# A change to a kernel

A Trainium2 kernel in raw Bass. Each change is traced through the code before it is run; then its result is given, and at the end why.

## The inputs

From the reference program:

~~~python
D_MODEL = 1024
BATCH = 1
SEQ = 256
DEPTH = 2
DEC_BATCH = 8
DEC_SEQ = 1
PAST_LEN = 1024
PAGE_SIZE = 128
N_META = 16
N_EVEN = (DEPTH + 1) // 2
N_ODD = DEPTH // 2
CHUNK = 128
RET_HEADS = 4
RET_DK = 64
RET_DV = 128
S5_WIDTH = 512
S5_GROUP = 16
S5_GROUPS = S5_WIDTH // S5_GROUP
S5_STATE = 64
RWKV_HEAD = 64
RWKV_WIDTH = 512
RWKV_HEADS = RWKV_WIDTH // RWKV_HEAD
LORA_W = 64
LORA_A = 64
LORA_G = 128
RWKV_PROJ = 3 * RWKV_WIDTH + LORA_W + LORA_A + LORA_G
RWKV_GN_EPS = 64e-5
MLA_HEADS = 8
Q_LORA = 384
KV_LORA = 256
QK_NOPE = 64
QK_ROPE = 32
V_HEAD = 64
MLA_WIDTH = MLA_HEADS * V_HEAD
MLA_SCALE = (QK_NOPE + QK_ROPE) ** -0.5
ROPE_THETA = 10000.0
N_EGROUPS = 4
E_PER_GROUP = 4
N_EXPERTS = N_EGROUPS * E_PER_GROUP
FINE_TOPK = 2
D_EXPERT = 256
DN_ALPHA = (2 * DEPTH) ** 0.25
DN_BETA = (8 * DEPTH) ** -0.25
EVEN_IN = 2 * RET_HEADS * RET_DK + 2 * RET_HEADS * RET_DV + S5_WIDTH
EVEN_OUT = RET_HEADS * RET_DV + S5_WIDTH
ODD_OUT = RWKV_WIDTH + MLA_WIDTH
~~~

The reference program's inputs, by name, type and shape:

~~~text
x_prompt: float32 [1, 256, 1024]
x_sample: float32 [8, 1, 1024]
state_ret: float32 [1, 8, 4, 64, 128]
state_s5_re: float32 [1, 8, 32, 64]
state_s5_im: float32 [1, 8, 32, 64]
state_wkv: float32 [1, 8, 8, 64, 64]
state_shift: float32 [1, 8, 1792]
cache_kv: float32 [80, 1, 128, 256]
cache_krope: float32 [80, 1, 128, 32]
page_table: int32 [8, 8]
meta_tokens: float32 [16, 1024]
ev_w_in: float32 [1, 1024, 2048]
ret_gn_g: float32 [1, 512]
ret_gn_b: float32 [1, 512]
s5_a_re: float32 [1, 32, 64]
s5_a_im: float32 [1, 32, 64]
s5_log_dt: float32 [1, 32]
s5_b_re: float32 [1, 32, 64, 16]
s5_b_im: float32 [1, 32, 64, 16]
s5_c_re: float32 [1, 32, 16, 64]
s5_c_im: float32 [1, 32, 16, 64]
s5_d: float32 [1, 512]
s5_w_glu: float32 [1, 512, 512]
s5_b_glu: float32 [1, 512]
ev_w_out: float32 [1, 1024, 1024]
od_w_in: float32 [1, 1024, 2464]
rwkv_mu: float32 [1, 1792]
rwkv_w0: float32 [1, 512]
rwkv_w2: float32 [1, 64, 512]
rwkv_a0: float32 [1, 512]
rwkv_a2: float32 [1, 64, 512]
rwkv_g2: float32 [1, 128, 512]
rwkv_k_k: float32 [1, 512]
rwkv_k_a: float32 [1, 512]
rwkv_r_k: float32 [1, 8, 64]
rwkv_gn_g: float32 [1, 512]
rwkv_gn_b: float32 [1, 512]
mla_q_norm: float32 [1, 384]
mla_w_qb: float32 [1, 384, 768]
mla_kv_norm: float32 [1, 256]
mla_w_uk: float32 [1, 256, 8, 64]
mla_w_uv: float32 [1, 256, 8, 64]
od_w_out: float32 [1, 1024, 1024]
ln1_g: float32 [2, 1024]
ln1_b: float32 [2, 1024]
ln2_g: float32 [2, 1024]
ln2_b: float32 [2, 1024]
moe_w_coarse: float32 [2, 1024, 4]
moe_b_coarse: float32 [2, 4]
moe_w_fine: float32 [2, 4, 1024, 4]
moe_b_fine: float32 [2, 4, 4]
moe_w_gate: float32 [2, 16, 1024, 256]
moe_w_up: float32 [2, 16, 1024, 256]
moe_w_down: float32 [2, 16, 256, 1024]
~~~

## The kernel

This version passes the check below. Parts that the changes do not touch are left out, as marked.

~~~python
import math
from contextlib import ExitStack
import numpy as np
import concourse.bass as bass
from concourse import mybir
F32 = mybir.dt.float32
I32 = mybir.dt.int32
ALU = mybir.AluOpType
ACT = mybir.ActivationFunctionType
AX = mybir.AxisListType
P = 128
D = 1024
# ... lines 13 to 15 left out
NT = NPR + NB
# ... lines 17 to 21 left out
RH, RDK, RDV = 4, 64, 128
SG_N, SC_N, SP_N = 32, 16, 64
GP = SG_N // 2
CL = 8
# ... lines 26 to 29 left out
WH, WD = 8, 64
# ... lines 31 to 35 left out
MH, NOPE, ROPE, VH = 8, 64, 32, 64
QL, KVL = 384, 256
# ... lines 38 to 131 left out
class Steps:
    def __init__(self, eng, own):
        self.eng, self.own, self.n = eng, own, {}
    def mark(self, ins, sem):
        ins.then_inc(sem, 1)
        self.n[sem.name] = self.n.get(sem.name, 0) + 1
    def do(self, ins, sem=None):
        sem = self.own if sem is None else sem
        self.mark(ins, sem)
        self.eng.wait_ge(sem, self.n[sem.name])
# ... lines 142 to 147 left out
def program(nc, a, outs):
    sems = {}
    with ExitStack() as ctx:
        def sb(name, shape, dt=F32):
            return ctx.enter_context(nc.sbuf_tensor(name, shape, dt))
        def sem(name):
            return ctx.enter_context(nc.semaphore(name))
        def ev(name):
            if name not in sems:
                sems[name] = sem(name)
            return sems[name]
# ... lines 159 to 168 left out
        v_full, v_free, a_full, a_free = sem("v_full"), sem("v_free"), sem("a_full"), sem("a_free")
        w_in = [sem(f"w_in{i}") for i in range(NSLOT)]
        dve_step, act_step, pool_step = sem("dve_step"), sem("act_step"), sem("pool_step")
        def dram(name, shape):
            return nc.dram_tensor(name, shape, F32, kind="Internal").ap()
        u_dram, y_dram = dram("u_tok_dram", [NT, 512]), dram("y_tok_dram", [NT, 512])
        srow_dram = dram("srow_dram", [NB, 1024])
        def cst(name):
            o, w = COFF[name]
            return CST[:, o:o + w]
# ... lines 179 to 181 left out
        def part(o, *dims):
            n = int(np.prod(dims))
            assert o + n <= SCRATCH, (o, dims)
            v = S[:, o:o + n]
            if len(dims) == 1:
                return v
            names = "abcd"[:len(dims)]
            return v.rearrange("p (" + " ".join(names) + ") -> p " + " ".join(names), **dict(zip(names[1:], dims[1:])))
# ... lines 190 to 196 left out
        eps = {1e-5: cst("eps")[:, 0:1], 64e-5: cst("eps")[:, 1:2], 1e-6: cst("eps")[:, 2:3]}
        QK, GATE, VF, UF = (part(o, 4, NT) for o in (M_QK, M_GATE, M_VF, M_UF))
# ... lines 199 to 226 left out
        OT, OSQ, OSD = part(M_R3, 4, NT), part(M_R3 + 1120, 4, NT), part(M_R3 + 2240, 4, NT)
# ... lines 228 to 265 left out
        s5_loads = [
            (A_RE, a["s5_a_re"][0].rearrange("(g two) s -> g (two s)", two=2)),
            (A_IM, a["s5_a_im"][0].rearrange("(g two) s -> g (two s)", two=2)),
            (LDT, a["s5_log_dt"].rearrange("l (g two) -> (l g) two", two=2)),
        ]
        for j, n in enumerate(("s5_b_re", "s5_b_im")):
            s5_loads.append((BRAW[:, j], a[n][0].rearrange("(g two) s c -> (two s) g c", two=2)))
        for j, n in enumerate(("s5_c_re", "s5_c_im")):
            for t in range(2):
                for two in range(2):
                    s5_loads.append((CN[:, j, t, two * SP_N:(two + 1) * SP_N],
                                     a[n][0].rearrange("(t g two) c s -> t two g c s", t=2, two=2)[t, two]))
        router_loads = []
        for l in range(2):
# ... lines 280 to 282 left out
            router_loads.append((RB[:, l, 0:4], a["moe_b_coarse"][l:l + 1, :].to_broadcast([P, 4])))
            router_loads.append((RB[:, l, 4:20], a["moe_b_fine"][l:l + 1].rearrange("l g e -> l (g e)").to_broadcast([P, 16])))
# ... lines 285 to 310 left out
            fills[S_ODO + j] = [(SLOT_view(SLOT, S_ODO + j, KD, 256), a["od_w_out"][0].rearrange("(k p) c -> p k c", p=P)[:, :, 256 * j:256 * j + 256])]
        def landed(n):
            return sum(16 * len(fills[m]) for m in range(n % NSLOT, n + 1, NSLOT))
# ... lines 314 to 319 stand in the diff
        XR, XK, XV = XM[:, 0:4], XM[:, 4:8], XM[:, 8:12]
        DIF = part(9520, RT_N, NT)
        SW, AS, KK = (part(9520 + 1120 * i, 4, NT) for i in range(3))
        TW, GX = part(12880, NT), part(13160, NT)
        GG, K2, CS, RTF, ATF, KTF, BTF, KLF, BLF, BON = (part(13440 + 1120 * i, 4, NT) for i in range(10))
        YW = CS
        E1, E2, E3 = (part(1120 * i, 4, NT) for i in range(3))
# ... lines 327 to 331 left out
        WKS = resv(0, 32, WD)
        SV5, SVV = part(30272, 5, WD), part(30592, 32)
        SAS, SYS = part(30624, 32), part(30656, 32)
        NTM, TM_, TTM, XX = (part(25664 + 1024 * i, 2, 4, P) for i in range(4))
        ST = part(29760, 2, 4, WD)
        AKT, RBT, RKT = (part(1024 * i, 2, 4, P) for i in range(3))
# ... lines 338 to 347 stand in the diff
        KRR, RT1, RT2 = part(6160, NT), part(6440, NT), part(6720, NT)
        Q96, K96 = part(18432, MH, NT), part(20672, MH, NT)
# ... lines 350 to 371 left out
        def odd_pe(pe, V, A, close, until, slot, used, to_fm, project, fm_sums, out_and_moe):
# ... lines 373 to 407 left out
            pe.wait_ge(ev("wkv_in"), 1)
            n_st = 0
            for tt, (c0, r) in enumerate(PT):
# ... lines 411 to 424 left out
                for par in range(2):
                    pe.wait_ge(ev("t_init"), 2 * tt + par + 1)
# ... lines 427 to 459 left out
                for h in range(WH):
                    ins = pe.matmul(heads(b, r)[64 * (h % 2):64 * (h % 2) + 64, h // 2, :], TA[:r, WD * h:WD * h + WD], RBT[:r, h % 2, h // 2, 0:r], start=True, stop=True)
# ... lines 462 to 465 left out
                for c in range(nch):
                    b = V.claim()
                    k = slice(WC * c, WC * c + rc)
                    for h in range(WH):
                        o, hs = slice(64 * (h % 2), 64 * (h % 2) + 64), slice(WD * h, WD * h + WD)
                        pe.matmul(b[o, WD * (h // 2):WD * (h // 2) + WD], TA[k, hs], BLK[k, hs], start=True, stop=True)
                        q = b[o, 256 + WD * (h // 2):256 + WD * (h // 2) + WD]
                        pe.matmul(q, BLK[k, hs], TV[k, hs], start=True, stop=False)
                        ins = pe.matmul(q, KLK[k, hs], VTK[k, hs], start=False, stop=True)
# ... lines 475 to 477 left out
                for h in range(WH):
                    o, hs = slice(64 * (h % 2), 64 * (h % 2) + 64), slice(WD * h, WD * h + WD)
                    q = heads(by, r)[o, h // 2, :]
                    pe.matmul(q, TV[:r, hs], RBT[:r, h % 2, h // 2, 0:r], start=(h < 2), stop=False, skip_group_check=True)
                    pe.matmul(q, VTK[:r, hs], RKT[:r, h % 2, h // 2, 0:r], start=False, stop=True, skip_group_check=True)
                until("gc")
                for c in range(nch):
# ... lines 485 to 489 left out
                    for h in range(WH):
                        o = slice(64 * (h % 2), 64 * (h % 2) + 64)
                        ins = pe.matmul(b[o, WD * (h // 2):WD * (h // 2) + WD], GTM[o, c, h // 2, :], ST[o, n_st % 2, h // 2, :], start=True, stop=True)
                    close(V, ins, "state")
                    for h in range(WH):
                        o = slice(64 * (h % 2), 64 * (h % 2) + 64)
# ... lines 496 to 501 left out
            for hp in range(4):
                ins = pe.transpose(b[0:WD, P * hp:P * hp + P], ST[:, n_st % 2, hp, :], ident)
# ... lines 504 to 506 left out
            for m in range(4):
                ins = pe.transpose(b[:, NB * m:NB * m + NB], YR8[0:NB, P * m:P * m + P], ident[:NB, :NB])
            close(V, ins, "yw_smp")
# ... lines 510 to 517 stand in the diff
            ukv = S_UKV
            uk, uv = SLOT_view(SLOT, ukv, 2, 512), SLOT_view(SLOT, ukv, 2, 512, 1024)
            slot(S_QB)
# ... lines 521 to 529 left out
            for h in range(MH):
# ... lines 531 to 538 left out
            for h in range(MH):
                until(f"q{h}")
                b = V.claim()
                close(V, pe.matmul(b[0:96, 0:NT], cst("perm32")[0:96, 0:96], Q96[0:96, h, :], start=True, stop=True), f"qr{h}")
            pe.wait_ge(ev("cnf_ready"), 1)
            for h in range(MH):
# ... lines 545 to 631 left out
            for q in range(NB // 2):
                b = V.claim()
                for sm in (2 * q, 2 * q + 1):
                    o, f = b[0:MH, KVL * (sm % 2):KVL * (sm % 2) + KVL], slice(MH * sm, MH * sm + MH)
# ... lines 636 to 641 left out
            for k in range(2):
                for sm in range(NB):
                    ins = pe.transpose(b[:, 64 * k + MH * sm:64 * k + MH * sm + MH], O8[0:MH, sm, P * k:P * k + P], ident[:MH, :MH])
# ... lines 645 to 647 left out
            for h in range(MH):
                o = slice(64 * (h % 2), 64 * (h % 2) + 64)
                for k in range(2):
                    ins = pe.matmul(b[o, NB * (h // 2):NB * (h // 2) + NB], uv[:, k, VH * h:VH * h + VH], OLT[:, k, h:64:MH], start=(k == 0), stop=(k == 1))
            close(V, ins, "yd_smp")
            used(ukv, V)
            until(f"yd{MH - 1}")
            out_and_moe(1, S_ODO)
            pe.wait_ge(ev("ln_done"), 4)
            for t, (c0, r) in enumerate(TT):
                for h in range(2):
                    b = V.claim()
# ... lines 660 to 666 stand in the diff
                b = V.take()
                s.do(dve.tensor_copy(SHO[0:NB + 1, P * q:P * q + P * n], b[0:NB + 1, 0:P * n]), v_free)
            s.mark(sub(DIF[:, :, 1:NPR], PR[:, :, 0:NPR - 1], PR[:, :, 1:NPR]), dve_step)
            s.mark(dve.tensor_scalar(DIF[:, :, 0], PR[:, :, 0], -1.0, None, ALU.mult), dve_step)
            b = V.take()
            s.do(sub(DIF[:, :, NPR:NT], b[:, 0:RT_N * NB].rearrange("p (m b) -> p m b", m=RT_N), PR[:, :, NPR:NT]), v_free)
            dve.wait_ge(dve_step, s.n["dve_step"])
            s.do(mul(DIF, DIF, bc(vec("rwkv_mu", 0, RT_N), [P, RT_N, NT], 2)))
            s.do(add(XM, DIF, PR), ev("xm_ready"))
            v4 = lambda name, w=NT: bc(vec(name, 0, 4), [P, 4, w], 2)
            until("as")
            s.do(mul(KK, XK, v4("rwkv_k_k")))
            s.do(mul(E1, KK, KK), ev("kk_sq_in"))
            s.do(dve.tensor_scalar(E3, AS, -1.0, None, ALU.add))
            s.do(mul(E3, E3, v4("rwkv_k_a")))
            s.do(dve.scalar_tensor_tensor(K2, E3, 1.0, XK, ALU.add, ALU.mult))
            for m in range(4):
                ins = dve.tensor_tensor_scan(CS[:, m, 0:NPR], cst("scan"), SW[:, m, 0:NPR], 0.0, ALU.mult, ALU.add)
                s.do(ins, ev("cs_ready") if m == 3 else None)
            s.do(sub(ATF[:, :, 0:NPR], CS[:, :, 0:NPR], SW[:, :, 0:NPR]))
            nf = NPR // WC
            chunks = lambda v: v[:, :, 0:nf * WC].rearrange("p m (c l) -> p m c l", l=WC)
            s.do(sub(chunks(KLF), chunks(CS), chunks(CS)[:, :, :, WC - 1:WC].to_broadcast([P, 4, nf, WC])))
            s.do(sub(KLF[:, :, nf * WC:NPR], CS[:, :, nf * WC:NPR], CS[:, :, NPR - 1:NPR].to_broadcast([P, 4, NPR - nf * WC])), ev("exp_in"))
            until("kk_sq")
            s.do(dve.tensor_scalar(E2, E2, 1e-12, None, ALU.max))
            s.do(dve.reciprocal(E2, E2))
            s.do(mul(KK, KK, E2))
            s.do(mul(E1, XR, v4("rwkv_r_k")))
            s.do(mul(E1, E1, K2), ev("bonus_in"))
            s.do(mul(BTF, KK, AS))
            cols = slice(NPR, NT)
            s.mark(dve.tensor_scalar(SMP[:, 0], KK[:, :, cols], -1.0, None, ALU.mult), dve_step)
# ... lines 700 to 704 left out
            for m in range(4):
                b = V.take()
                s.do(mul(BON[:, m, :], b[:, 0:NT], XV[:, m, :]), v_free)
            pc_ = slice(0, NPR)
            s.do(mul(RTF[:, :, pc_], RTF[:, :, pc_], XR[:, :, pc_]))
            s.do(dve.scalar_tensor_tensor(ATF[:, :, pc_], ATF[:, :, pc_], -1.0, KK[:, :, pc_], ALU.mult, ALU.mult))
# ... lines 711 to 713 left out
            s.do(mul(KTF[:, :, pc_], K2[:, :, pc_], KTF[:, :, pc_]), ev("wkv_in"))
            dve.wait_ge(ev("stores"), 16 * 8)
# ... lines 716 to 720 left out
            for tt, (c0, r) in enumerate(PT):
                for dst in (ATK, BLK, KLK, VTK):
                    empty(dst[:r, :], 512, r)
                def heads(b, n):
                    return b[:n, 0:4 * n].rearrange("p (h x) -> p h x", h=4)
                def mk(name):
                    return bc(cst(name)[:r, 0:r], [r, 4, r], 1)
                for par in range(2):
# ... lines 729 to 733 left out
                    for dst, name in ((AKT, "strictT"), (RBT, "inclT"), (RKT, "inclT")):
                        b = V.take()
                        s.do(mul(m_(dst), heads(b, r), mk(name)), v_free)
# ... lines 737 to 755 left out
                for c in range(nch):
                    s.do(mul(GTM[:, c], bc(cst("id64"), [P, 4, WD], 1), bc(PL[:, :, 4 * tt + c], [P, 4, WD], 2)))
                    b = V.take()
                    s.do(dve.tensor_copy(CCM[:, c], b[:, 256:512].rearrange("p (h x) -> p h x", h=4)))
                    s.do(add(GTM[:, c], GTM[:, c], b[:, 0:256].rearrange("p (h x) -> p h x", h=4)), v_free)
                for c in range(nch):
                    b = V.take()
# ... lines 763 to 789 stand in the diff
            for m in range(3):
                s.do(dve.scalar_tensor_tensor(QAN[:, m, :], QA[:, m, :], vec("mla_q_norm", m), MSD[:, 0], ALU.mult, ALU.mult), ev("qan_ready") if m == 2 else None)
            until("kv_var")
# ... lines 793 to 798 stand in the diff
            s.do(add(KRR, RT1, RT2), ev("krr_ready"))
            for q in range(4):
                b = V.take()
                s.do(dve.tensor_copy(WUKT[0:64, 2 * q:2 * q + 2, :], b[0:64, :].rearrange("p (h c) -> p h c", h=2)), v_free)
            ro = slice(64, 96)
            for h in range(MH):
                b = V.take()
                s.do(mul(RT2[ro], b[ro, 0:NT], cst("sinr")[ro]))
                s.do(mul(RT1[ro], Q96[ro, h, :], cst("cosr")[ro]))
                s.do(add(Q96[ro, h, :], RT1[ro], RT2[ro]), v_free)
            s.do(dve.tensor_copy(K96[ro], bc(KRR[ro], [32, MH, NT], 1)), ev("k96_rope"))
            for t, (c0, r) in enumerate(TT):
# ... lines 811 to 817 stand in the diff
            b = V.take()
            s.do(dve.memset(QLP[0:96], 0.0))
            s.do(dve.tensor_copy(QLF[0:96, 0:2, :], b[0:96, 0:128].rearrange("p (k f) -> p k f", k=2)))
# ... lines 821 to 824 left out
            def take_scores(h):
                for t, (c0, r) in enumerate(PT):
                    b = V.take()
                    if c0:
                        s.do(dve.tensor_scalar(SCM[:r, h % 2, t, 0:c0], b[:r, 0:c0], SCALE, None, ALU.mult))
                    s.do(dve.scalar_tensor_tensor(SCM[:r, h % 2, t, c0:c0 + r], b[:r, c0:c0 + r], SCALE, cst("causal")[:r, 0:r], ALU.mult, ALU.add), v_free)
# ... lines 831 to 844 stand in the diff
                for half in range(2):
                    b = V.take()
                    o = SCS[0:64, 512 * half:512 * half + 512]
                    s.do(dve.tensor_copy(o, b[0:64, :]) if h == 0 else add(o, o, b[0:64, :]), v_free)
            b = V.take()
            s.do(add(SCS[0:64, PAST:PAST + NB], b[0:64, 0:NB], cst("curmask")[0:64, :]), v_free)
            s.do(dve.tensor_reduce(STS[0:64, 0:1], SCS[0:64, :], AX.X, ALU.max, negate=True))
            s.do(dve.tensor_scalar(STS[0:64, 0:1], STS[0:64, 0:1], SCALE, None, ALU.mult), ev("ss_ready"))
            dve.wait_ge(ev("ps_exp"), 1)
            s.do(dve.reciprocal(STS[0:64, 2:3], STS[0:64, 1:2]))
            s.do(dve.tensor_scalar(SCS[0:64, :], SCS[0:64, :], STS[0:64, 2:3], None, ALU.mult), ev("ps_ready"))
# ... lines 856 to 859 left out
            for q in range(NB // 2):
                b = V.take()
                s.do(dve.tensor_copy(O8[0:MH, 2 * q:2 * q + 2, :], b[0:MH, :].rearrange("p (s c) -> p s c", s=2)), v_free)
# ... lines 863 to 867 left out
            s.do(dve.tensor_copy(STS[:, 3:4], MIXS1[:, 0, NPR:NPR + 1]), ev("mix_ready"))
            out_and_moe(1)
# ... lines 870 to 872 left out
        def odd_act(act, A, s, empty, std, moe):
            for m in range(RT_N):
                empty(PR[:, m, :], NT)
            for m in range(3):
                empty(QA[:, m, :], NT)
# ... lines 878 to 883 left out
            for m in range(4):
                empty(SW[:, m, :], NT, ACT.Sigmoid, bias=vec("rwkv_w0", m))
            for m in range(4):
                empty(AS[:, m, :], NT, ACT.Sigmoid, bias=vec("rwkv_a0", m))
            for m in range(4):
                empty(GG[:, m, :], NT)
            for m in range(4):
                empty(E2[:, m, :], NT, ACT.Sqrt)
            act.wait_ge(ev("exp_in"), 1)
            act.activation(ATF[:, :, 0:NPR], ATF[:, :, 0:NPR], ACT.Exp, scale=-DECAY).then_inc(ev("exps"), 1)
            act.activation(KLF[:, :, 0:NPR], KLF[:, :, 0:NPR], ACT.Exp, scale=DECAY).then_inc(ev("exps"), 1)
            act.activation(RTF[:, :, 0:NPR], CS[:, :, 0:NPR], ACT.Exp, scale=-DECAY).then_inc(ev("exps"), 1)
            act.activation(KTF[:, :, 0:NPR], CS[:, :, 0:NPR], ACT.Exp, scale=DECAY).then_inc(ev("exps"), 1)
            act.activation(PL[:, :, 0:8], CS[:, :, WC - 1:8 * WC:WC], ACT.Exp, scale=-DECAY)
            act.activation(PL[:, :, 8], CS[:, :, NPR - 1], ACT.Exp, scale=-DECAY).then_inc(ev("exps"), 1)
            act.activation(SMP[:, 1], SW[:, :, NPR:NT], ACT.Exp, scale=-DECAY).then_inc(ev("exps"), 1)
# ... lines 900 to 907 stand in the diff
            for h in range(MH):
                empty(K96[0:64, h, :], NT, rows=64)
            def exps(h):
                for t, (c0, r) in enumerate(PT):
                    act.wait_ge(ev("s_ready"), 3 * h + t + 1)
                    p = SCM[:r, h % 2, t, 0:c0 + r]
                    act.activation(p, p, ACT.Exp, bias=STAT[:r, h % 2, t, 0:1], accum_out=STAT[:r, h % 2, t, 1:2]).then_inc(ev("p_exp"), 1)
            exps(0)
            for h in range(MH):
                if h < MH - 1:
                    exps(h + 1)
                for half in range(2):
                    if h:
                        act.wait_ge(*kt_read[h - 1, half])
                    for k in range(3):
                        empty(KT3[half][k][0:96, :], 512, rows=96)
                b = A.take()
                o = 64 * (h % 2)
                act.activation(MIXS1[o:o + 64, h // 2, 0:NPR], b[o:o + 64, 0:NPR], ACT.Copy).then_inc(a_free, 1)
            act.wait_ge(ev("ss_ready"), 1)
# ... lines 928 to 933 stand in the diff
            pool.wait_ge(ev("ln_done"), 2)
            pool.dma_start(WKS, a["state_wkv"][0].rearrange("b h (two i) j -> (b h two) i j", two=2)).then_inc(ev("smp2_in"), 16)
            pool.wait_ge(*mark["srow2"])
            pool.dma_start(srow2_dram, SROW2[0:NB, :]).then_inc(ev("srow2_out"), 16)
            pool.wait_ge(ev("srow2_out"), 16)
            for q in range(5):
# ... lines 940 to 950 stand in the diff
                    page = pool.value_load(PTAB[0:1, i:i + 1], min_val=0, max_val=a["cache_krope"].shape[0] - 1)
                    pool.dma_start(CK[:, sm, pg, 256:288], a["cache_krope"][bass.ds(page, 1), 0].rearrange("o p c -> p (o c)")).then_inc(ev(f"cache_krope_in{sm}"), 16)
        def odd_sp(sp, store, fill, over_capacity_sp):
            for n in range(S_OD + NSLOT, S_ODO):
                fill(n)
# ... lines 956 to 965 stand in the diff
            for t, (c0, r) in enumerate(PT):
                store(outs[12][0, 0, c0:c0 + r, :], CT9[:r, t, 0:256])
                store(outs[14][0, 0, c0:c0 + r, :], CT9[:r, t, 256:288])
            sp.wait_ge(*mark["cs8"])
# ... lines 970 to 975 stand in the diff
                    page = sp.value_load(PTAB[0:1, i:i + 1], min_val=0, max_val=a["cache_kv"].shape[0] - 1)
                    sp.dma_start(CK[:, sm, pg, 0:256], a["cache_kv"][bass.ds(page, 1), 0].rearrange("o p c -> p (o c)")).then_inc(ev(f"cache_kv_in{sm}"), 16)
# ... lines 978 to 982 left out
            store(outs[0][0, 0:P - NM, :], YOUT[NM:P, 0, :])
            store(outs[0][0, P - NM:2 * P - NM, :], YOUT[:, 1, :])
            store(outs[0][0, 2 * P - NM:SEQ, :], YOUT[0:NM, 2, :])
            store(outs[1].rearrange("b s d -> (b s) d"), YOUT[NM:NM + NB, 2, :])
        @block.tensor
        def _(pe):
# ... lines 989 to 999 left out
            def to_fm(src, name, r_of=TT, tiles=4):
                for m in range(tiles):
                    b = V.claim()
                    for t, (c0, r) in enumerate(r_of):
                        ins = pe.transpose(b[:, c0:c0 + r], src[:r, t, P * m:P * m + P], ident[:r, :r])
                    close(V, ins, name)
            def project(n, m2, width, src, kt, ring, name, cols=None):
                b = ring.claim()
                w = SLOT_view(SLOT, n, kt, width)
                for k in range(kt):
                    ins = pe.matmul(b[:, 0:NT], w[:, k, P * m2:P * m2 + P], src[:, k, :], start=(k == 0), stop=(k == kt - 1))
# ... lines 1011 to 1123 left out
            for h in range(2):
                b = V.claim()
                for m in range(4):
                    src = QK if h == 0 else VF
# ... lines 1128 to 1151 left out
            def fm_sums(src, kmat, tiles, together, name, ready, ring=V):
                if ready:
                    pe.wait_ge(ev(ready), fm_sums.n.setdefault(ready, 0) + 1)
                    fm_sums.n[ready] += 1
                for m in range(tiles):
                    if m == 0 or not together:
                        b = ring.claim()
                    ins = pe.matmul(b[:, 0:NT], kmat, src[:, m, :], start=(m == 0 or not together), stop=(m == tiles - 1 or not together))
                    if m == tiles - 1 or not together:
                        close(ring, ins, name)
# ... lines 1162 to 1166 left out
            def over_capacity_pe(l):
                pe.wait_ge(ev("over_known"), l + 1)
                over = pe.value_load(OVER[0:1, l:l + 1], min_val=0, max_val=1)
                with pe.If(over > 0):
# ... lines 1171 to 1175 left out
                    with pe.Fori(0, NE) as e:
# ... lines 1177 to 1183 left out
                        pe.matmul(banks[6][:, 0:NT], cst("ones")[0:NE, :], XROW[0:NE, :], start=True, stop=True).then_inc(ev(f"x_full{l}"), 1)
# ... lines 1185 to 1191 left out
            def out_and_moe(l, s_out):
                mixr, mixs = ((MIXR, MIXS), (MIXR1, MIXS1))[l]
                pe.wait_ge(ev("mix_ready"), 2 * (l + 1))
                for j in range(4):
                    slot(s_out + j)
                    w = SLOT_view(SLOT, s_out + j, KD, 256)
                    for m2 in range(2):
                        b = V.claim()
                        for k in range(KD):
                            src = mixr[:, k, :] if k < 4 else mixs[:, k - 4, :]
# ... lines 1202 to 1286 left out
                def group(i, last):
# ... lines 1288 to 1296 left out
                    if not last:
# ... lines 1298 to 1314 left out
                fm_sums(RES, cst("ones"), KD, True, "ln_mean", None)
                fm_sums(LSQ, cst("ones"), KD, True, "ln_var", "ln_sq", A)
            out_and_moe(0, S_EVO)
            odd_pe(pe, V, A, close, until, slot, used, to_fm, project, fm_sums, out_and_moe)
        @block.vector
        def _(dve):
# ... lines 1321 to 1324 left out
            def empty(dst, width=None, rows=P):
                b = V.take()
                src = b[:rows, 0:width or int(np.prod(dst.shape[1:]))]
                s.do(dve.tensor_copy(dst, src if len(dst.shape) == 2 else src.rearrange("p (a b) -> p a b", a=dst.shape[1])), v_free)
            def mul(o, x, y):
                return dve.tensor_tensor(o, x, y, ALU.mult)
            def add(o, x, y):
# ... lines 1332 to 1339 stand in the diff
            b = V.take()
            s.do(dve.tensor_copy(CTT.rearrange("p j g c -> p (j g c)"), b[:, 0:512]), v_free)
            dve.wait_ge(ev("s5_in"), 16 * len(s5_loads))
# ... lines 1343 to 1345 left out
            dt = bc(row[2][:, 4:6], [GP, 2, SP_N], 2)
# ... lines 1347 to 1350 left out
            s.do(dve.tensor_scalar(t2, t1, 1.0 / (2 * math.pi), None, ALU.mult))
# ... lines 1352 to 1354 left out
            for c in (c1, c2, 2 * math.pi - c1 - c2):
                s.do(dve.scalar_tensor_tensor(t1, t2, -c, t1, ALU.mult, ALU.add))
            PI = 3.1415925
            s.do(dve.tensor_scalar(t2, t1, math.pi / 2, None, ALU.add))
            s.do(dve.tensor_scalar(t3, t2, PI, -2 * math.pi, ALU.is_gt, ALU.mult))
# ... lines 1360 to 1376 left out
            s.do(sub(t0, t0, t1))
# ... lines 1378 to 1386 left out
            def cmul(ore, oim, xr, xi, yr, yi, last=None, q1=q1, q2=q2):
                n, sh = int(np.prod(xr.shape[1:])), xr.shape
# ... lines 1389 to 1405 left out
            sh = [P, GP, CL + 1, SC_N]
# ... lines 1407 to 1417 left out
            for m in range(4):
                scale = RDK ** -0.5 if m < 2 else 1.0
# ... lines 1420 to 1439 left out
            ar = bc(PW[:, 0, CL, :], [P, 2, GP], 1)
            ai = bc(PW[:, 1, CL, :], [P, 2, GP], 1)
            q1, q2 = part(M_BB + 512, 256), part(M_BB + 768, 256)
            w1, w2 = q1[:, 0:2 * GP].rearrange("p (j g) -> p j g", j=2), q2[:, 0:2 * GP].rearrange("p (j g) -> p j g", j=2)
            for c in range(NCH):
# ... lines 1445 to 1448 left out
                s.mark(sub(nxt[:, 0], w1[:, 0], w2[:, 1]), dve_step)
                s.do(add(nxt[:, 1], w1[:, 1], w2[:, 0]))
            h0 = [HS[:, j, :, NCH:HCOL].rearrange("p g b -> p b g") for j in range(2)]
            ab = [bc(SV[:, j, :], [P, NB, GP], 1) for j in range(2)]
# ... lines 1453 to 1457 left out
            for m in range(4):
                b = V.take()
                s.do(dve.scalar_tensor_tensor(YF[:, m, :], UF[:, m, :], vec("s5_d", m), b[:, 0:NT], ALU.mult, ALU.add), v_free)
            until("glu")
            s.do(mul(MIXS, ZF, YF), ev("mix_ready"))
# ... lines 1463 to 1468 left out
            kd = cst("kdec").rearrange("p (t h) -> p t h", t=3)
            for t, (c0, r) in enumerate(PT):
                ins = mul(KDT[:r, t, :].rearrange("p (h d) -> p h d", h=RH), KTOK[:r, t, :].rearrange("p (h d) -> p h d", h=RH),
                          bc(kd[:r, t, :], [r, RH, RDK], 2))
                s.do(ins, ev("kdec_ready") if t == 2 else None)
            msk = cst("retmask").rearrange("p (h x) -> p h x", h=RH)
# ... lines 1475 to 1479 left out
            s.do(mul(TOUT, bc(KS, [P, 16, RDV], 2), bc(VS, [P, 16, RDV], 1)))
            s.do(dve.scalar_tensor_tensor(RETS, RETS, cst("gam"), TOUT, ALU.mult, ALU.add), ev("rets_ready"))
            s.do(mul(TOUT, RETS, bc(QS, [P, 16, RDV], 2)))
            s.do(dve.tensor_reduce(PARTO, TOUT.rearrange("p d v -> p v d"), AX.X, ALU.add), ev("parto_ready"))
            b = V.take()
# ... lines 1485 to 1502 stand in the diff
                b = V.take()
                s.do(dve.scalar_tensor_tensor(RES[:, :, :], bc(b[:, 0:NT], [P, KD, NT], 1), -1.0 / D, RES[:, :, :], ALU.mult, ALU.add), v_free)
# ... lines 1505 to 1508 left out
                s.do(mul(RES[:, :, :], RES[:, :, :], bc(LSD, [P, KD, NT], 1)))
                for m in range(KD):
                    ins = dve.tensor_scalar(XT[:, m, :], RES[:, m, :], vec(g, KD * l + m), vec(bias, KD * l + m), ALU.mult, ALU.add)
                    s.do(ins, ev("ln_done") if m == KD - 1 else None)
            layer_norm.n = 0
            def out_and_moe(l):
                for m in range(KD):
                    b = V.take()
                    s.do(dve.scalar_tensor_tensor(RES[:, m, :], XT[:, m, :], ALPHA, b[:, 0:NT], ALU.mult, ALU.add), v_free)
                layer_norm("ln1_g", "ln1_b", l, f"ln1_{l}")
                s.do(dve.tensor_scalar(RES[:, :, :], XT[:, :, :], ALPHA, None, ALU.mult))
# ... lines 1520 to 1526 left out
                rank = bc(cst("rank"), [P, 3, 4], 1)
                b4 = lambda v: v.to_broadcast([P, 3, 4])
# ... lines 1529 to 1532 left out
                def first_max(x, onehot, mx, tmp, tmp1, sem=None):
                    s.do(dve.tensor_reduce(mx, x, AX.X, ALU.max))
                    s.do(dve.tensor_tensor(tmp, x, b4(mx), ALU.is_equal))
                    s.do(mul(tmp, tmp, rank))
                    s.do(dve.tensor_reduce(tmp1, tmp, AX.X, ALU.max))
                    s.do(dve.tensor_tensor(onehot, tmp, b4(tmp1), ALU.is_equal), sem)
                lc = LG[:, :, 0:4]
                first_max(lc, R[0], r1[0], R[1], r1[1], ev("group_ready"))
                s.do(sub(R[2], lc, b4(r1[0])), ev("lc_shift"))
                dve.wait_ge(ev("lc_exp"), 2 * l + 1)
                s.do(dve.tensor_reduce(r1[2], R[2], AX.X, ALU.add))
# ... lines 1544 to 1547 left out
                s.do(dve.tensor_reduce(PLACE, POS, AX.X, ALU.add))
                s.do(dve.tensor_reduce(CNT[:, 0:1], CNT, AX.X, ALU.max))
                s.do(dve.tensor_scalar(OVER[:, l:l + 1], CNT[:, 0:1], CAP + 0.5, None, ALU.is_gt), ev("over_known"))
                for g in range(NG):
                    for t in range(3):
                        ins = dve.tensor_scalar(DSP[:, t, g, :], cst("iota"), PLACE[:, t:t + 1], R[0][:, t, g:g + 1], ALU.is_equal, ALU.mult)
# ... lines 1554 to 1576 left out
                def at(v, g):
# ... lines 1578 to 1583 left out
                def down_taken(e, i):
                    for h in range(2):
                        b = V.take()
                        y = at(YG, i)[:, 512 * h:512 * h + 512]
                        s.do(dve.tensor_copy(y, b[:, :]) if e == 0 else add(y, y, b[:, :]), v_free)
                def group(i, last):
# ... lines 1590 to 1596 left out
                    if not last:
                        pack_taken()
                    down_taken(3, i)
                free0, h0 = s.n["v_free"], s.n.get("h_ready", 0)
# ... lines 1601 to 1611 left out
                with dve.If(over > 0):
# ... lines 1613 to 1616 left out
                    dve.tensor_tensor(R[4], R[4], bc(PLACE, t34, 2), ALU.mult).then_inc(mine, 1)
                    dve.wait_ge(mine, 2)
                    mul(g4(XC), bc(R[0], [P, 3, 4, 4], 3), bc(R[4], [P, 3, 4, 4], 2)).then_inc(ev(f"x_comb{l}"), 1)
# ... lines 1620 to 1622 left out
                    with dve.Fori(0, NE) as e:
                        mul(XROW[0:NE, :], XCT[0:NE, :], ident[0:NE, bass.ds(e, 1)].to_broadcast([NE, NT])).then_inc(ev(f"x_row{l}"), 1)
# ... lines 1625 to 1633 left out
                            ins = add(RES[:, m, :], RES[:, m, :], banks[m][:, 0:NT])
                        ins.then_inc(mine, 1)
                        dve.wait_ge(mine, e * 2 + 4)
# ... lines 1637 to 1643 stand in the diff
            s = Steps(act, act_step)
            for dst, src in x_loads:
                act.dma_start(dst, src).then_inc(ev("x_in"), 16)
            for dst, src in s5_loads:
                act.dma_start(dst, src).then_inc(ev("s5_in"), 16)
            for dst, src in vec_loads:
                act.dma_start(dst, src).then_inc(ev("vec_in"), 16)
            def empty(dst, width, f=ACT.Copy, rows=P, **kw):
                b = A.take()
                return act.activation(dst, b[:rows, 0:width], f, **kw).then_inc(a_free, 1)
# ... lines 1654 to 1679 left out
            for q in range(8):
                b = A.take()
                act.activation(Y[0:HCOL, :, P * (q // 2):P * (q // 2) + P].rearrange("p t (g two c) -> p two g t c", two=2, c=SC_N)[:, q % 2],
# ... lines 1683 to 1686 left out
            for m in range(4):
                empty(YF[:, m, :], NT, ACT.Sigmoid, bias=vec("s5_b_glu", m))
            act.wait_ge(ev("y_out"), 32)
            for h in range(RH):
                empty(OT[:, h, 0:NPR], NPR)
            def std(sd, n, e, ring_tiles):
                for m in range(ring_tiles):
                    empty(sd[:, m, :], NT, ACT.Sqrt, scale=1.0 / n, bias=eps[e])
            std(OSD, RDV, 1e-5, 4)
            def ln_std():
                b = A.take()
                act.activation(LSD, b[:, 0:NT], ACT.Sqrt, scale=1.0 / D, bias=eps[1e-5]).then_inc(ev("lsd_ready"), 1)
# ... lines 1699 to 1738 left out
        def _(pool):
            s = Steps(pool, pool_step)
            for dst, src in router_loads:
                pool.dma_start(dst, src).then_inc(ev("router_in"), 16)
            for j, n in enumerate(("state_s5_re", "state_s5_im")):
                pool.dma_start(H0R[:, j, :], a[n][0].rearrange("b (g two) s -> (b g) (two s)", two=2)).then_inc(ev("h0_in"), 16)
            pool.wait_ge(ev("bb_ready"), 1)
            sh = [P, GP, CL, SC_N]
            bb = [BB[:, j].unsqueeze(2).to_broadcast(sh) for j in range(2)]
            w1, w2 = TP[:, 0], TP[:, 1]
            def powers(j):
                return PW[:, j, CL - 1::-1, :].rearrange("p l g -> p g l").unsqueeze(3).to_broadcast(sh)
            for o, (x, y, op) in enumerate(((0, 0, ALU.subtract), (0, 1, ALU.add))):
                for h in range(0, GP, 8):
                    g = slice(h, h + 8)
                    s.mark(pool.tensor_tensor(w1[:, g], bb[0][:, g], powers(x if o == 0 else 1)[:, g], ALU.mult), pool_step)
                    s.do(pool.tensor_tensor(w2[:, g], bb[1][:, g], powers(1 if o == 0 else 0)[:, g], ALU.mult))
                    last = o == 1 and h == 8
                    s.do(pool.tensor_tensor(BI[:, o, g], w1[:, g], w2[:, g], op), ev("bi_ready") if last else None)
# ... lines 1758 to 1764 left out
            for q in range(4):
                pool.dma_start(VS[q:P:4, :], srow_dram[:, 512:1024].rearrange("b (h v) -> b h v", v=RDV)).then_inc(ev("smp_in"), 16)
            pool.wait_ge(*mark["y_chunk"])
            pool.dma_start(RETS, a["state_ret"][0].rearrange("b h (q d) v -> (b h q) d v", q=4)).then_inc(ev("smp_in"), 16)
# ... lines 1769 to 1778 stand in the diff
                for dst, src in fills[n]:
                    sp.dma_start(dst, src).then_inc(w_in[n % NSLOT], 16)
            def over_capacity_sp(l):
# ... lines 1782 to 1816 left out
            for j, n in enumerate((5, 7)):
                store(outs[n][0].rearrange("b (g two) s -> (b g) (two s)", two=2), HROW[:, j, :])
                store(outs[n - 1][0, 0].rearrange("(g two) s -> g (two s)", two=2), HROW[0:GP, 2 + j, :])
            sp.wait_ge(ev("rets_ready"), 1)
            store(outs[3][0].rearrange("b h (q d) v -> (b h q) d v", q=4), RETS)
            sp.wait_ge(*mark["ret_state"])
            store(outs[2][0, 0].rearrange("h d v -> d h v"), RSTO[0:RDK])
            for n in range(S_MOE[0] + 1, S_OD):
                fill(n)
            for n in range(S_OD, S_OD + NSLOT):
# ... lines 1827 to 1833 stand in the diff
        "od_w_in", "rwkv_mu", "rwkv_w0", "rwkv_w2", "rwkv_a0", "rwkv_a2", "rwkv_g2", "rwkv_k_k", "rwkv_k_a",
        "rwkv_r_k", "rwkv_gn_g", "rwkv_gn_b", "mla_q_norm", "mla_w_qb", "mla_kv_norm", "mla_w_uk", "mla_w_uv",
        "od_w_out", "ln1_g", "ln1_b", "ln2_g", "ln2_b", "moe_w_coarse", "moe_b_coarse", "moe_w_fine",
        "moe_b_fine", "moe_w_gate", "moe_w_up", "moe_w_down"]
_OUTS = [(1, SEQ, D), (NB, 1, D), (1, 1, RH, RDK, RDV), (1, NB, RH, RDK, RDV), (1, 1, SG_N, SP_N), (1, NB, SG_N, SP_N),
         (1, 1, SG_N, SP_N), (1, NB, SG_N, SP_N), (1, 1, WH, WD, WD), (1, NB, WH, WD, WD), (1, 1, RP), (1, NB, RP),
         (1, 1, NPR, KVL), (NB, 1, 1, KVL), (1, 1, NPR, ROPE), (NB, 1, 1, ROPE)]
def kernel(**inputs):
# ... lines 1842 to 1846 left out
    for name in _INS + ["consts"]:
        v = np.ascontiguousarray(inputs[name]) if name != "consts" else const_table()
        arrays[f"in_{name}"] = v
        args[name] = nc.dram_tensor(f"in_{name}", v.shape, _mybir.dt.from_np(v.dtype), kind="ExternalInput").ap()
    shapes = list(_OUTS)
    outs = [nc.dram_tensor(f"out_{i}", sh, F32, kind="ExternalOutput").ap() for i, sh in enumerate(shapes)]
    program(nc, args, outs)
    r = _run(nc, [arrays], core_ids=[0])
    return tuple(r.results[0][f"out_{i}"] for i in range(len(_OUTS)))
~~~

## The check

Each version is built for the chip and then run in the instruction-level simulator with its race detector on. The run must end, and the outputs must be finite and agree with the reference within bounds. A version can fail by a data race, a semaphore race, a deadlock, NaN or inf, wrong values, a read of memory that it has not written, or a refusal by the build. The simulator fills memory that was never written with NaN and refuses most reads of bytes that still belong to an earlier tile.

## Change 1, to the kernel above

~~~diff
--- before.py
+++ after.py
@@ -314,6 +314,8 @@
         kt_read = {}
         slot_done = {}
         mark = {}
+        def bc(v, shape, at):
+            return v.unsqueeze(at).to_broadcast(shape)
         block = ctx.enter_context(nc.Block())
         PR, QA, CKV, KRF = part(0, RT_N, NT), part(3920, 3, NT), part(4760, 2, NT), part(5320, NT)
         XM = part(5600, RT_N, NT)
@@ -338,10 +340,10 @@
         TA = part(3072, 512)
         ATK, BLK, KLK, VTK = (part(5600 + 512 * i, 512) for i in range(4))
         AK, TV, RE, GTM, CCM = part(9520, 512), part(10032, 512), part(10544, 4, P), part(11056, 4, 4, WD), part(12080, 4, 4, WD)
-        SWO = part(3072, WH, WD)
-        TS = part(9520, 32, WD)
-        YR8 = part(11600, 512)
-        OSQ1, OSD1 = E1, E2
+        SWO = part(15072, WH, WD)
+        TS = part(14560, 16, WD)
+        YR8 = part(14560, 512)
+        OSQ1, OSD1 = part(25872, 4, NT), part(26992, 4, NT)
         MIXR1, MIXS1 = part(28460, 4, NT), part(29580, 4, NT)
         CK = part(0, NB, NPG, 288)
         WUKT, QAN, MSQ, MSD = part(0, MH, KVL), part(2048, 3, NT), part(2888, 3, NT), part(5600, 2, NT)
@@ -510,8 +512,8 @@
             until("yw")
             until("yw_smp")
             fm_sums(YW, cst("blk"), 4, False, "hn_mean", None)
+            fm_sums(MSQ, cst("ones"), 3, True, "qa_var", "qa_sq", A)
             fm_sums(OSQ1, cst("blk"), 4, False, "hn_var1", "hn_sq", A)
-            fm_sums(MSQ, cst("ones"), 3, True, "qa_var", "qa_sq", A)
             fm_sums(MSQ, cst("ones"), 2, True, "kv_var", "kv_sq", A)
             b = V.claim()
             close(V, pe.matmul(b[:, 0:NT], cst("perm32"), KRF, start=True, stop=True), "kr_rope")
@@ -660,7 +662,7 @@
                     for i in range(4):
                         ins = pe.transpose(b[:r, P * i:P * i + P], XT[:, 4 * h + i, c0:c0 + r], ident)
                     close(V, ins, "y_rows")
-        def odd_dve(dve, V, s, until, empty, mul, add, sub, bc, head_norm, out_and_moe):
+        def odd_dve(dve, V, s, until, empty, mul, add, sub, centre, scale, out_and_moe):
             dve.wait_ge(ev("od_in"), 16 * len(od_loads))
             for q in range(0, RT_N, 4):
                 n = min(4, RT_N - q)
@@ -763,27 +765,13 @@
                     s.do(add(ST[:, (n_st + 1) % 2], b[:, 0:256].rearrange("p (h x) -> p h x", h=4), CCM[:, c]), v_free)
                     n_st += 1
             b = V.take()
+            dve.wait_ge(ev("sys_ready"), 2)
             s.do(dve.tensor_copy(SWO[0:WD], b[0:WD, :].rearrange("p (h x) -> p h x", h=WH)), v_free)
-            dve.wait_ge(ev("smp2_in"), 16 * 12)
-            sh = [P, 32, WD]
-            q_ = [bc(SV5[:, q, :], sh, 1) for q in range(5)]
-            s.do(mul(TS, WKS, q_[0]))
-            s.do(dve.tensor_reduce(SAS, TS, AX.X, ALU.add))
-            s.do(mul(WKS, WKS, q_[1]))
-            s.do(mul(TS, bc(SAS, sh, 2), q_[2]))
-            s.do(add(WKS, WKS, TS))
-            s.do(mul(TS, bc(SVV, sh, 2), q_[3]))
-            s.do(add(WKS, WKS, TS), ev("wks_ready"))
-            s.do(mul(TS, WKS, q_[4]))
-            s.do(dve.tensor_reduce(SYS, TS, AX.X, ALU.add), ev("sys_ready"))
             b = V.take()
             s.do(dve.tensor_copy(YW[:, :, NPR:NT], b[:, 0:4 * NB].rearrange("p (m b) -> p m b", m=4)), v_free)
+            s.do(mul(MSQ, QA, QA), ev("qa_sq"))
             until("yw")
-            head_norm(YW, OSQ1, OSD1, WD, "rwkv_gn_g", "rwkv_gn_b", YW, "hn_var1")
-            s.do(add(YW, YW, BON))
-            s.do(mul(MIXR1, YW, GG), ev("mix_ready"))
-            dve.wait_ge(ev("stores"), 16 * 10)
-            s.do(mul(MSQ, QA, QA), ev("qa_sq"))
+            centre(YW, OSQ1, WD)
             until("qa_var")
             s.do(mul(MSQ[:, 0:2], CKV, CKV), ev("kv_sq"))
             s.do(dve.reciprocal(MSD[:, 0], MSD[:, 0]))
@@ -793,6 +781,9 @@
             s.do(dve.reciprocal(MSD[:, 1], MSD[:, 1]))
             for m in range(2):
                 s.do(dve.scalar_tensor_tensor(CNF[:, m, :], CKV[:, m, :], vec("mla_kv_norm", m), MSD[:, 1], ALU.mult, ALU.mult), ev("cnf_ready") if m == 1 else None)
+            scale(YW, OSD1, "rwkv_gn_g", "rwkv_gn_b", YW, "hn_var1")
+            s.do(add(YW, YW, BON))
+            s.do(mul(MIXR1, YW, GG), ev("mix_ready"))
             b = V.take()
             s.do(mul(RT2, b[:, 0:NT], cst("sinr")), v_free)
             s.do(mul(RT1, KRF, cst("cosr")))
@@ -811,7 +802,7 @@
                 empty(VM[:r, t, :], 512, r)
             for t, (c0, r) in enumerate(TT):
                 empty(CT9[:r, t, :], 288, r)
-            dve.wait_ge(ev("stores"), 16 * 10)
+            dve.wait_ge(ev("wkv_out"), 16 * 2)
             empty(CS8[0:NB, :], 288, NB)
             b = V.take()
             s.do(dve.tensor_copy(C8T[0:96], b[0:96, 0:3 * NB].rearrange("p (k b) -> p k b", k=3)), v_free)
@@ -831,14 +822,14 @@
                     s.do(dve.tensor_reduce(STAT[:r, h % 2, t, 0:1], SCM[:r, h % 2, t, 0:c0 + r], AX.X, ALU.max, negate=True), ev("s_ready"))
             take_scores(0)
             for h in range(MH):
-                if h < MH - 1:
-                    take_scores(h + 1)
                 for t, (c0, r) in enumerate(PT):
                     dve.wait_ge(ev("p_exp"), 3 * h + t + 1)
                     st = STAT[:r, h % 2, t, :]
                     s.do(dve.reciprocal(st[:, 2:3], st[:, 1:2]))
                     p = SCM[:r, h % 2, t, 0:c0 + r]
                     s.do(dve.tensor_scalar(p, p, st[:, 2:3], None, ALU.mult), ev("p_ready") if t == 2 else None)
+                if h < MH - 1:
+                    take_scores(h + 1)
                 for j, (j0, rj) in enumerate(PT):
                     b = V.take()
                     s.do(dve.tensor_copy(PTS[:rj, j, j0:NPR], b[:rj, j0:NPR]), v_free)
@@ -900,8 +891,8 @@
             for tt, (c0, r) in enumerate(PT):
                 b = A.take()
                 act.activation(YW[:, :, c0:c0 + r], b[:, 0:4 * r].rearrange("p (h x) -> p h x", h=4), ACT.Copy).then_inc(a_free, 1)
+            empty(MSD[:, 0, :], NT, ACT.Sqrt, scale=1.0 / QL, bias=eps[1e-6])
             std(OSD1, WD, 64e-5, 4)
-            empty(MSD[:, 0, :], NT, ACT.Sqrt, scale=1.0 / QL, bias=eps[1e-6])
             empty(MSD[:, 1, :], NT, ACT.Sqrt, scale=1.0 / KVL, bias=eps[1e-6])
             for h in range(MH):
                 empty(Q96[0:96, h, :], NT, rows=96)
@@ -928,6 +919,12 @@
             act.activation(SCS[0:64, :], SCS[0:64, :], ACT.Exp, bias=STS[0:64, 0:1], scale=SCALE, accum_out=STS[0:64, 1:2]).then_inc(ev("ps_exp"), 1)
             moe(1)
         def odd_pool(pool, s):
+            def row_sums(dst, sem=None):
+                w = WD // 2
+                while w > 1:
+                    s.do(pool.tensor_tensor(TS[:, :, 0:w], TS[:, :, 0:w], TS[:, :, w:2 * w], ALU.add))
+                    w //= 2
+                s.do(pool.tensor_tensor(dst, TS[:, :, 0], TS[:, :, 1], ALU.add), sem)
             pool.wait_ge(*mark["out0"])
             for dst, src in od_loads:
                 pool.dma_start(dst, src).then_inc(ev("od_in"), 16)
@@ -940,11 +937,27 @@
                 for ih in range(2):
                     pool.dma_start(SV5[ih:P:2, q, :], srow2_dram[:, 512 * q:512 * q + 512].rearrange("b (h d) -> b h d", d=WD)).then_inc(ev("smp2_in"), 16)
             pool.dma_start(SVV, srow2_dram[:, 2560:3072].rearrange("b (x i) -> b x i", i=32)).then_inc(ev("smp2_in"), 16)
-            pool.wait_ge(ev("sys_ready"), 1)
+            pool.wait_ge(ev("wkv_in"), 1)
+            pool.wait_ge(ev("smp2_in"), 16 * 12)
+            sh = [P, 16, WD]
+            q_ = [bc(SV5[:, q, :], sh, 1) for q in range(5)]
+            for half in range(2):
+                hs = slice(16 * half, 16 * half + 16)
+                st, tt = WKS[:, hs, :], pool.tensor_tensor
+                s.do(tt(TS, st, q_[0], ALU.mult))
+                row_sums(SAS[:, hs])
+                s.do(tt(st, st, q_[1], ALU.mult))
+                s.do(tt(TS, bc(SAS[:, hs], sh, 2), q_[2], ALU.mult))
+                s.do(tt(st, st, TS, ALU.add))
+                s.do(tt(TS, bc(SVV[:, hs], sh, 2), q_[3], ALU.mult))
+                s.do(tt(st, st, TS, ALU.add), ev("wks_ready"))
+                s.do(tt(TS, st, q_[4], ALU.mult))
+                row_sums(SYS[:, hs], ev("sys_ready"))
             pool.dma_start(yrow_dram.rearrange("b (x i) -> b x i", i=32), SYS).then_inc(ev("yrow_out"), 16)
             pool.wait_ge(ev("yrow_out"), 16)
             pool.dma_start(YR8[0:NB, :], yrow_dram).then_inc(ev("yr8_in"), 16)
             pool.wait_ge(*mark["qlat"])
+            pool.wait_ge(ev("wkv_out"), 16 * 2)
             for sm in range(NB):
                 for pg in range(NPG):
                     i = NPG * sm + pg
@@ -956,10 +969,10 @@
             sp.wait_ge(*mark["sho"])
             store(outs[10][0], SHO[0:1, :])
             store(outs[11][0], SHO[1:NB + 1, :])
-            sp.wait_ge(ev("wks_ready"), 1)
-            store(outs[9][0].rearrange("b h (two i) j -> (b h two) i j", two=2), WKS)
+            sp.wait_ge(ev("wks_ready"), 2)
+            store(outs[9][0].rearrange("b h (two i) j -> (b h two) i j", two=2), WKS, "wkv_out")
             sp.wait_ge(*mark["swo"])
-            store(outs[8][0, 0].rearrange("h i j -> i h j"), SWO[0:WD])
+            store(outs[8][0, 0].rearrange("h i j -> i h j"), SWO[0:WD], "wkv_out")
             for n in range(S_ODO, S_ODO + 3):
                 fill(n)
             sp.wait_ge(*mark["ct9"])
@@ -970,6 +983,7 @@
             store(outs[13].rearrange("b l s c -> (b l s) c"), CS8[0:NB, 0:256])
             store(outs[15].rearrange("b l s c -> (b l s) c"), CS8[0:NB, 256:288])
             sp.wait_ge(*mark["qlat"])
+            sp.wait_ge(ev("wkv_out"), 16 * 2)
             for sm in range(NB):
                 for pg in range(NPG):
                     i = NPG * sm + pg
@@ -1332,8 +1346,6 @@
                 return dve.tensor_tensor(o, x, y, ALU.add)
             def sub(o, x, y):
                 return dve.tensor_tensor(o, x, y, ALU.subtract)
-            def bc(v, shape, at):
-                return v.unsqueeze(at).to_broadcast(shape)
             for k in range(KD):
                 empty(XT[:, k, :])
             empty(VC[:, 0:NVEC])
@@ -1485,18 +1497,20 @@
             s.do(dve.tensor_copy(RSTO[0:RDK], b[0:RDK, :].rearrange("p (h v) -> p h v", h=RH)), v_free)
             b = V.take()
             s.do(dve.tensor_copy(OT[:, :, NPR:NT], b[:, 0:RH * NB].rearrange("p (h b) -> p h b", h=RH)), v_free)
-            def head_norm(x, sq, sd, n, g, bias, out, last):
+            def centre(x, sq, n):
                 for m in range(4):
                     b = V.take()
                     s.do(dve.scalar_tensor_tensor(x[:, m, :], b[:, 0:NT], -1.0 / n, x[:, m, :], ALU.mult, ALU.add), v_free)
                 s.do(mul(sq, x, x), ev("hn_sq"))
+            def scale(x, sd, g, bias, out, last):
                 until(last)
                 s.do(dve.reciprocal(sd, sd))
                 s.do(mul(x, x, sd))
                 for m in range(4):
                     s.do(dve.tensor_scalar(out[:, m, :], x[:, m, :], vec(g, m), vec(bias, m), ALU.mult, ALU.add))
             until("o_fm")
-            head_norm(OT, OSQ, OSD, RDV, "ret_gn_g", "ret_gn_b", OT, "hn_var")
+            centre(OT, OSQ, RDV)
+            scale(OT, OSD, "ret_gn_g", "ret_gn_b", OT, "hn_var")
             until("proj7")
             s.do(mul(MIXR, OT, GATE), ev("mix_ready"))
             def layer_norm(g, bias, l, tag):
@@ -1637,7 +1651,7 @@
                 layer_norm("ln2_g", "ln2_b", l, f"ln2_{l}")
             dve.wait_ge(ev("stores"), 16 * 6)
             out_and_moe(0)
-            odd_dve(dve, V, s, until, empty, mul, add, sub, bc, head_norm, out_and_moe)
+            odd_dve(dve, V, s, until, empty, mul, add, sub, centre, scale, out_and_moe)
         @block.scalar
         def _(act):
             A = Ring(act, AB, a_full, a_free)
@@ -1769,10 +1783,10 @@
             odd_pool(pool, s)
         @block.sync
         def _(sp):
-            out_n = [0]
-            def store(dst, src):
-                sp.dma_start(dst, src).then_inc(ev("stores"), 16)
-                out_n[0] += 16
+            out_n = {}
+            def store(dst, src, sem="stores"):
+                sp.dma_start(dst, src).then_inc(ev(sem), 16)
+                out_n[sem] = out_n.get(sem, 0) + 16
             def fill(n):
                 if n >= NSLOT:
                     sp.wait_ge(*slot_done[n - NSLOT])
@@ -1827,7 +1841,8 @@
                 fill(n)
             over_capacity_sp(0)
             odd_sp(sp, store, fill, over_capacity_sp)
-            sp.wait_ge(ev("stores"), out_n[0])
+            for name, n in out_n.items():
+                sp.wait_ge(ev(name), n)
 _INS = ["x_prompt", "x_sample", "state_ret", "state_s5_re", "state_s5_im", "state_wkv", "state_shift", "cache_kv",
         "cache_krope", "page_table", "meta_tokens", "ev_w_in", "ret_gn_g", "ret_gn_b", "s5_a_re", "s5_a_im",
         "s5_log_dt", "s5_b_re", "s5_b_im", "s5_c_re", "s5_c_im", "s5_d", "s5_w_glu", "s5_b_glu", "ev_w_out",
~~~

### Trace

1. Hunks in order.
   - `bc` moves up to program scope.
   - SWO, TS, YR8, OSQ1 and OSD1 get new offsets, and TS halves to 16 rows.
   - PE issues the `qa_var` sums before `hn_var1`.
   - `odd_dve` takes `centre, scale` in place of `bc, head_norm`.
   - DVE loses the sample WKV update and its `smp2_in` wait, gains `dve.wait_ge(ev("sys_ready"), 2)`, squares QA earlier, and splits the head norm around QAN and CNF. One `stores` wait goes.
   - The CS8 wait moves to `wkv_out`.
   - DVE normalises head h before `take_scores(h + 1)`.
   - ACT takes MSD[:, 0] before OSD1.
   - Pool gains the update in two halves plus `row_sums`, and a `wkv_out` wait before CK.
   - SP waits for `wks_ready` 2, stores WKS and SWO on `wkv_out`, and waits for it before CK.
   - `out_n` becomes a dict.

2. New offsets, in words. TS is 16·64 = 1024, so 14560..15584. YR8 is 14560..15072 and SWO is 15072..15584. The ten-buffer list starts at 13440 with step 1120: GG 13440..14560, K2 14560..15680, CS (= YW) 15680..16800, and BON 23520..24640. TS therefore lies wholly in K2 and touches neither GG nor YW, both of which stay live.

3. Does Pool write TS while K2 is still needed? Pool runs `pool.wait_ge(ev("wkv_in"), 1)`. The increment sits on `s.do(mul(KTF[:, :, pc_], K2[:, :, pc_], KTF[:, :, pc_]), ev("wkv_in"))`, a K2 read, and the DVE queue is strict FIFO. Other printed K2 reads, such as the bonus product, come earlier. Lines 711 to 713 are left out but precede this one. No printed line after it names K2. The overlap is ordered.

4. Are Pool's operands loaded? WKS is one DMA, SV5 is 5·2 = 10 and SVV is 1: twelve in all, and `pool.wait_ge(ev("smp2_in"), 16 * 12)` needs every one. The wait removed from DVE reappears here, on the only compute engine that now reads those bytes.

5. `row_sums` by hand. With w = 32 columns 0:32 += 32:64; then 16, 8, 4 and 2; at w = 1 the loop ends and dst = column 0 + column 1. The total covers 64 columns. The in-place output equals input 0 exactly, and the second input is disjoint. Shapes: TS[:, :, 0] is [P,16], SAS[:, hs] is [P,16], and `bc(SAS[:, hs], sh, 2)` is [P,16,64]. The product order matches the removed code: q0 sum, q1, q2, SVV with q3, then q4. All operands are SBUF fp32, so GpSimd's lack of PSUM access does not matter.

6. Pool following Pool: the Trainium skill's GPSIMD page says consecutive Pool instructions are no barrier between cores. Each one here goes through `s.do`, which marks it and then waits. With a named semaphore, `self.n` counts 1 then 2 for `wks_ready` and `sys_ready`, and each value is waited on. Half 1 overwrites TS only after half 0's `sys_ready` wait.

7. SWO against TS: SWO covers the top half of TS. DVE writes it after `sys_ready` ≥ 2, whose second increment is on the last read of TS. YR8's DMA is issued from Pool after that same wait and after `yrow_out`. SWO and YR8 meet at 15072 without overlap. Could the wait deadlock? Pool needs `wkv_in` and the srow2 loads, both fed by DVE work before the WKV loop. It does not.

8. OSQ1 is 25872..26992 and OSD1 26992..28112. They lie over NTM, TM_ and TTM (25664..28736), which belong to the WKV loop. DVE writes OSQ1 after taking the `hn_mean` banks, issued by PE behind that loop; matmuls complete in program order. MIXR1 starts at 28460, clear of OSD1.

9. MSQ (2888..3728) is now written before `until("yw")`. It overlaps RKT (2048..3072) and TA (3072..3584). DVE has by then taken the `yw_smp` bank, and PE's reads of RKT and TA come earlier in its order. The removed `stores` wait of 160 guarded the old SWO at 3072..3584; that buffer has left MSQ.

10. Ring order. PE on A: qa_var 1, hn_var1 4, kv_var 1. ACT: MSD[:, 0], OSD1 four, MSD[:, 1]. They agree. DVE's V takes are unchanged: four `hn_mean`, then `kr_rope`. PE waits `qa_sq` (given before centre), then `hn_sq` 2 (centre), then `kv_sq` (after qa_var). DVE's `until("kv_var")` needs qa_var, hn_var1 and kv_var finished by PE and ACT, and qa_sq, hn_sq and kv_sq are already given. No cycle. MSQ[:, 0:2] is rewritten after `until("qa_var")`, so PE has read it.

11. Do the delayed YW, BON and GG reads meet an overwrite? QAN is 2048..2888. Q96 is 18432..20672 and K96 20672..22912, which is ACT's early reach; YW ends at 16800 and BON starts at 23520. CNF's offset is in lines left out and it is now written before BON, GG and OSD1 are used; printed lines show no clash, but this stays unproved. CK (0..18432) loads behind `qlat`, later in DVE's order than MIXR1.

12. `wkv_out`: two DMAs of 16, each waiter asks 32, so only both complete satisfies it. DVE waits before CS8; Pool and SP wait before CK, which covers SWO. WKS sits in `resv`; whether CT9 or VM shares those bytes is in lines left out. The `stores` waits of 96 and 128 still count the same stores: the eighth is outs[11], and the ninth is now behind `ct9`. A left-out wait above 160 would hang; none is printed.

13. Attention reorder. At h = 0 DVE waits p_exp 1..3, which ACT's `exps(0)` gives from s_ready 1..3. It then takes scores 1 (s_ready 4..6), which ACT's `exps(1)` awaits. At h = 3 it waits p_exp 10..12, given by `exps(3)` from scores taken at the end of DVE's trip 2. At h = 7 no scores follow. Normalising takes no bank, so V order holds: three scores, then PTS. SCM parity h+1 was last read for h−1, whose PTS banks are already taken.

14. Names: `scale = RDK ** -0.5` in the vector block precedes `def scale`, so the call sees the function, and `odd_dve` gets it as a parameter. `bc` is defined before all its closures. `out_n.items()` waits for both semaphores at the end.

15. No fault follows from the printed lines. The riskiest new access is Pool's TS over K2, closed by `pool.wait_ge(ev("wkv_in"), 1)`, with SWO over TS closed by `dve.wait_ge(ev("sys_ready"), 2)`. The remaining doubt is the unseen offsets of CNF, VM and CT9. The forecast is a pass.

Verdict before the run: it passes the check (chance of passing: 82 in 100).

### Result

The version passed the check.

## Why change 1 passed

A near version failed with a semaphore race:

~~~text
SemaphoreRace: DVE (I-6679) waits for semaphore $194 stores >= 160, which can be met by SP (I-9606) (incremented it to 144), SP (I-9608) (incremented it to 160) and also by SP (I-9608) (incremented it to 160), SP (I-9616) (incremented it to 176): on hardware the wait may pass after either.
~~~

From that version to this one:

~~~diff
--- before.py
+++ after.py
@@ -803,5 +803,5 @@
             for t, (c0, r) in enumerate(TT):
                 empty(CT9[:r, t, :], 288, r)
-            dve.wait_ge(ev("stores"), 16 * 10)
+            dve.wait_ge(ev("wkv_out"), 16 * 2)
             empty(CS8[0:NB, :], 288, NB)
             b = V.take()
@@ -958,5 +958,5 @@
             pool.dma_start(YR8[0:NB, :], yrow_dram).then_inc(ev("yr8_in"), 16)
             pool.wait_ge(*mark["qlat"])
-            pool.wait_ge(ev("stores"), 16 * 10)
+            pool.wait_ge(ev("wkv_out"), 16 * 2)
             for sm in range(NB):
                 for pg in range(NPG):
@@ -971,7 +971,7 @@
             store(outs[11][0], SHO[1:NB + 1, :])
             sp.wait_ge(ev("wks_ready"), 2)
-            store(outs[9][0].rearrange("b h (two i) j -> (b h two) i j", two=2), WKS)
+            store(outs[9][0].rearrange("b h (two i) j -> (b h two) i j", two=2), WKS, "wkv_out")
             sp.wait_ge(*mark["swo"])
-            store(outs[8][0, 0].rearrange("h i j -> i h j"), SWO[0:WD])
+            store(outs[8][0, 0].rearrange("h i j -> i h j"), SWO[0:WD], "wkv_out")
             for n in range(S_ODO, S_ODO + 3):
                 fill(n)
@@ -984,5 +984,5 @@
             store(outs[15].rearrange("b l s c -> (b l s) c"), CS8[0:NB, 256:288])
             sp.wait_ge(*mark["qlat"])
-            sp.wait_ge(ev("stores"), 16 * 10)
+            sp.wait_ge(ev("wkv_out"), 16 * 2)
             for sm in range(NB):
                 for pg in range(NPG):
@@ -1784,8 +1784,8 @@
         @block.sync
         def _(sp):
-            out_n = [0]
-            def store(dst, src):
-                sp.dma_start(dst, src).then_inc(ev("stores"), 16)
-                out_n[0] += 16
+            out_n = {}
+            def store(dst, src, sem="stores"):
+                sp.dma_start(dst, src).then_inc(ev(sem), 16)
+                out_n[sem] = out_n.get(sem, 0) + 16
             def fill(n):
                 if n >= NSLOT:
@@ -1842,5 +1842,6 @@
             over_capacity_sp(0)
             odd_sp(sp, store, fill, over_capacity_sp)
-            sp.wait_ge(ev("stores"), out_n[0])
+            for name, n in out_n.items():
+                sp.wait_ge(ev(name), n)
 _INS = ["x_prompt", "x_sample", "state_ret", "state_s5_re", "state_s5_im", "state_wkv", "state_shift", "cache_kv",
         "cache_krope", "page_table", "meta_tokens", "ev_w_in", "ret_gn_g", "ret_gn_b", "s5_a_re", "s5_a_im",
~~~

The place most easily broken is DVE's wait before `empty(CS8[0:NB, :], 288, NB)`. In the kernel before the change, another `dve.wait_ge(ev("stores"), 16 * 10)` stood before the MSQ square, so DVE had seen 160 before it wrote CT9. SP's next store stands behind `sp.wait_ge(*mark["ct9"])`, so it could not add to that count. Change 1 removes that earlier wait.

On DVE the near version kept only the later wait, which follows the CT9 writes. Its eighth store brings `stores` to 128. I-9606 and I-9608, likely the WKS and SWO stores, bring it to 144 and 160. I-9616, likely the first CT9 store, can already be in flight and brings it to 176. The message says 160 can then be met by different increments. The Trainium skill's DMA page gives the rule: a DMA's engines finish independently, so two DMAs in flight on one semaphore can fill a count before the earlier one has landed.

This version sends exactly those two stores to a separate semaphore, with `"wkv_out"` passed to `store`, and waits `dve.wait_ge(ev("wkv_out"), 16 * 2)`. Their sum is 32, so no partial completion and no CT9 store can meet it.

On a chip. No chip run of this version is shown, and a pass in the simulator leaves that open.

The trace in hindsight. The forecast was right. Step 12 decided it: two DMAs of 16 and a wait of 32 need both. It did not name the CT9 stores that made the shared count unsafe.

Step 12 is false in "A left-out wait above 160 would hang": the printed stores on `stores` go on past the eighth with six for CT9, two for CS8 and four at the end, twenty in all, or 320.

Step 13 is false in "taken at the end of DVE's trip 2": `take_scores(h + 1)` stands in the middle of the trip, after the normalising and before the PTS takes. Its conclusion about p_exp 10..12 holds all the same.

Steps 11 and 12 left the offsets of CNF and of WKS against CT9 or VM open on left-out lines; the passing run reports no clash there.

To carry over. When a change removes an early wait on a DMA semaphore that later stores also increment, check whether a remaining wait for the same count can now run beside those later stores; a semaphore used only by the awaited DMAs, waited for at its full total, closes it.
